# A change to a kernel

A Trainium2 kernel in Tile. Each change is traced through the code before it is run; then its result is given, and at the end why.

## The inputs

From the reference program:

~~~python
D_MODEL = 1024
BATCH = 1
SEQ = 512
DEPTH = 2
D_BRANCH = 512
M_HEADS = 4
M_HEAD_DIM = D_BRANCH // M_HEADS
M_CHUNK = 64
M_CONV = 4
R_BLOCKS = 8
R_BLOCK_DIM = D_BRANCH // R_BLOCKS
R_CONV = 4
R_C = 8.0
A_HEADS = 8
A_HEAD_DIM = D_BRANCH // A_HEADS
IDX_HEADS = 8
IDX_DIM = 64
TOPK_MAX = 256
Q_BLOCK = 128
ROPE_THETA = 10000.0
D_FF = 3 * D_MODEL
FFN_CONV = 3
EPS = 1e-6
IN_SPLITS = (
    2 * D_BRANCH,
    D_BRANCH,
    D_BRANCH,
    M_HEADS,
    M_HEADS,
    D_BRANCH,
    D_BRANCH,
    D_BRANCH,
    D_BRANCH,
    D_BRANCH,
    IDX_HEADS * IDX_DIM,
    IDX_DIM,
    IDX_HEADS,
    3 * D_MODEL,
)
N_IN = sum(IN_SPLITS)
CHUNK = 64
D_RWKV = D_MODEL // 2
HEAD_SIZE = 64
N_HEADS = D_RWKV // HEAD_SIZE
D_DECAY_LORA = max(32, int(round(1.8 * D_MODEL ** 0.5 / 32)) * 32)
D_AAA_LORA = max(32, int(round(1.8 * D_MODEL ** 0.5 / 32)) * 32)
D_MV_LORA = max(32, int(round(0.7 * D_MODEL ** 0.5 / 32)) * 32)
D_POOL = D_MODEL // 2
N_MOD = 6 * D_MODEL
def setup_inputs(seed=0):
    out = dict(first_inputs(seed))
    for name, value in second_inputs(seed + 1).items():
        if name != "x":
            out[name + "_2"] = value
    return out
def setup_inputs(seed=0):
    import zlib
    import numpy as np
    out = dict(_drawn_inputs(seed))
    spreads = {}
    factors = {'mlstm_conv_b': 5.5,
     'mlstm_i_bias': 64.0,
     'mlstm_norm': 5.305,
     'rglru_b_a': 44.713,
     'rglru_b_x': 23.775,
     'ffn_conv_b': 3.239,
     'norm_final': 2.729,
     'v_down_2': 2.987,
     'mu_v_2': 7.021,
     'w_up_2': 8.0,
     'a0_2': 8.0,
     'v0_2': 64.0,
     'v_up_2': 2.956,
     'k_k_2': 15.22,
     'k_a_2': 4.192,
     'lnx_g_2': 10.987,
     'lnx_b_2': 60.595,
     'pool_scale_2': 9.388,
     'norm_ffn': 4.118,
     'norm2_g_2': 3.491}
    for name, (base, spread) in spreads.items():
        noise = np.random.default_rng([zlib.crc32(name.encode()), seed]).standard_normal(out[name].shape)
        drawn = base * np.exp(spread * noise) if base else spread * noise
        out[name] = __import__('jax').numpy.asarray(drawn.astype(out[name].dtype))
    for name, factor in factors.items():
        out[name] = (out[name] * factor).astype(out[name].dtype)
    return out
~~~

## The kernel

This version passes the check below. Parts that the changes do not touch are left out, as marked.

~~~python
from contextlib import ExitStack, contextmanager
import ml_dtypes
import numpy as np
import concourse.bass as bass
import concourse.tile as tile
from concourse import mybir
from concourse._compat import with_exitstack
F32 = mybir.dt.float32
BF16 = mybir.dt.bfloat16
F32R = mybir.dt.float32r
I32 = mybir.dt.int32
ACTF = mybir.ActivationFunctionType
ALU = mybir.AluOpType
S = 512
DM = 1024
KD = 8
# ... lines 17 to 62 left out
VEC = {}
# ... lines 64 to 81 left out
SMALL = {}
def _small_plan():
    n = 0
    for l in range(DEPTH):
        for k, w in (("wa", 512), ("wx", 512), ("wa2", 512), ("g0", 512), ("gv", 512), ("pw", 512)):
# ... lines 87 to 89 left out
NSMALL = _small_plan()
CST = {}
def _cst_plan(block, items):
    o = 0
    for n, w in items:
        CST[n] = (block, o, o + w)
        o += w
    return o
# ... lines 98 to 105 stand in the diff
        b, lo, hi = CST[n]
        cs[b][:, lo:hi] = a
    i = np.arange(128)
    eye = np.eye(128, dtype=np.float32)
    put("ident", eye)
    put("cmask", np.where(i[:, None] <= i[None, :], 0, NEG))
    put("dmask", np.where(i[None, :] <= i[:, None], 0, NEG))
    put("ones", 1.0)
    put("bones", (i[:, None] // 64 == i[None, :] // 64).astype(np.float32))
    d = np.zeros((128, 2), np.float32)
    d[i, i // 64] = 1
    put("hsel", d)
    inv = (10000.0 ** (-np.arange(0, 64, 2) / 64)).astype(np.float32)
    put("inv", inv[i % 32][:, None])
    put("sgn", np.where(i % 64 < 32, -1.0, 1.0)[:, None])
    d = np.zeros((4, 16), np.float32)
    for g, w in enumerate(PW):
        d[g] = 1.0 / np.minimum(np.arange(1, 17), w)
    put("invc", d.reshape(1, 64))
# ... lines 125 to 138 stand in the diff
def pack(inp):
    inp = {k: np.asarray(v) for k, v in inp.items()}
    W = {}
    def fm(key, w):
        k, n = w.shape
        kt = k // 128
        if n % 128:
            w = np.concatenate([w, np.zeros((k, 128 - n % 128), w.dtype)], 1)
# ... lines 147 to 151 left out
    vec = np.zeros((128, NVEC), np.float32)
    def pv(key, a):
        lo, hi = VEC[key]
        vec[:, lo:hi] = np.ascontiguousarray(a).reshape(hi - lo, 128).T
    small = np.zeros((128, NSMALL), np.float32)
    def psm(key, a, r0=0):
        lo, hi = SMALL[key]
        small[r0:r0 + a.shape[0], lo:lo + a.shape[1]] = a
    for l in range(DEPTH):
# ... lines 161 to 163 left out
        z = np.zeros((DM, 20), np.float32)
# ... lines 165 to 178 left out
        for c in range(6):
            s = slice(c * 512, (c + 1) * 512)
# ... lines 181 to 186 left out
        ifb = np.zeros(128, np.float32)
# ... lines 188 to 199 left out
        for nm, src in (("wa", "rglru_w_a"), ("wx", "rglru_w_x")):
            lo = SMALL[nm, l][0]
            for n in range(8):
                i, e = divmod(n, 2)
                small[64 * e:64 * e + 64, lo + i * 128 + 64 * e:lo + i * 128 + 64 * e + 64] = inp[src][l, n]
# ... lines 205 to 209 left out
        mu3 = np.zeros(128, np.float32)
# ... lines 211 to 219 left out
        fm(("2g0", l), w[:, 2336:3360])
# ... lines 221 to 224 left out
        for c in range(6):
            s = slice(c * 512, min((c + 1) * 512, DFF2))
# ... lines 227 to 243 left out
        psm(("wa2", l), inp["w_up_2"][l])
        psm(("wa2", l), inp["a_up_2"][l], 64)
        psm(("g0", l), inp["g_up_2"][l][:128])
        psm(("gv", l), inp["g_up_2"][l][128:])
        if l:
            psm(("gv", l), inp["v_up_2"][l - 1], 32)
        psm(("pw", l), inp["pool_w_2"][l].transpose(1, 0, 2).reshape(128, 512))
# ... lines 251 to 253 left out
    wst = np.zeros((len(UNITS), 128, UNIT), np.float32)
# ... lines 255 to 257 left out
    return {
        "xT": np.ascontiguousarray(inp["x"][0].T),
# ... lines 260 to 262 left out
        "small": small,
# ... lines 264 to 271 left out
def kernel_body(ctx: ExitStack, tc: tile.TileContext, aps: dict, out: bass.AP, taps=None, stop=None,
                           start=None):
    nc = tc.nc
    V, A, G, T = nc.vector, nc.scalar, nc.gpsimd, nc.tensor
    taps = taps or {}
    cp = ctx.enter_context(tc.tile_pool(name="cp", bufs=1))
    wp = ctx.enter_context(tc.tile_pool(name="wp", bufs=2))
    sp = ctx.enter_context(tc.tile_pool(name="sp", bufs=4))
    cur = {n: (ctx.enter_context(tc.tile_pool(name="u" + n, bufs=b)), "u") for n, b in (("h", 16), ("v", 4))}
    dp = ctx.enter_context(tc.tile_pool(name="dp", bufs=1, space=bass.MemoryType.DRAM))
    @contextmanager
    def phase(sb, ps):
        with ExitStack() as e:
            new = {k: (e.enter_context(tc.tile_pool(name="u" + k, bufs=n)), "u") for k, n in sb.items()}
            new.update({k: (e.enter_context(tc.tile_pool(name="p" + k, bufs=n, space=bass.MemoryType.PSUM)), "p")
                        for k, n in ps.items()})
            old = dict(cur)
            cur.update(new)
            yield
            cur.clear()
            cur.update(old)
    def first_of(*tags):
        return next(t for t in tags if t in cur)
    def U(name, tag, shape=(128, 512), dt=F32):
        return cur[tag][0].tile(list(shape), dt, name=name, tag="u" + tag)
    def SM(name, n, bufs=4):
        return sp.tile([128, n], F32, name=name, tag=name, bufs=bufs)
    def MX(name, tag="lin"):
        return cur[tag][0].tile([128, 512], F32, name=name, tag="p" + tag)
# ... lines 301 to 309 left out
    def load_consts(b):
        if b == 0:
            cst[0] = cp.tile([128, NC0], F32, name="cst0")
            A.dma_start(cst[0], aps["c0"])
            return
        t = cp.tile([128, NC2 + NC3 // 2], F32, name=f"cst{b}", tag="cblk")
        n = NC1 if b == 1 else NC2 + NC3 // 2
        A.dma_start(t[:, :n], aps[f"c{b}"])
        cst[b] = t
        if b == 2:
            cst[3] = t[:, NC2:].bitcast(BF16)
# ... lines 321 to 328 stand in the diff
    def C(n, lo=0, hi=None):
        k, a, b = CST[n]
        return cst[k][:, a + lo:(b if hi is None else a + hi)]
    def VC(k, l=0):
        a, b = VEC[k, l]
        return vec[:, a:b]
    ident = C("ident")
    def split(src, nm, tag, scale=1.0, ltag=None):
        H = U(nm + "H", tag, dt=F32R)
        L = U(nm + "L", ltag or tag, dt=F32R)
        if isinstance(scale, float) and scale == 1.0:
            A.copy(H, src)
            V.tensor_sub(L, src, H.bitcast(F32))
        else:
            A.activation(H, src, ACTF.Copy if isinstance(scale, float) else ACTF.Identity, bias=0.0, scale=scale)
            V.scalar_tensor_tensor(L, src, scale, H.bitcast(F32), op0=ALU.mult, op1=ALU.subtract)
        return H, L
    def wunit(key, g, tag=None, sub=None):
# ... lines 347 to 358 left out
        with tc.high_priority(offset=300):
            for j, (h, l) in enumerate(cut):
                sl = slice(j * q, (j + 1) * q)
                A.copy(h[:, :q], raw[:, sl])
                sub(l[:, :q], raw[:, sl], h[:, :q].bitcast(F32), op=ALU.subtract)
        kc = kt // len(cut)
        def part(k, c):
            o = slice(k % kc * n + c.start, k % kc * n + c.stop)
            return [t[:, o] for t in cut[k // kc]]
        return part
    HALVES = (slice(0, S // 2), slice(S // 2, S))
    ALL = slice(0, S)
    later = []
    def run_later(n=None):
        if n and later:
            later[0][0] -= n
        while later and (n is None or later[0][0] <= 0):
# ... lines 376 to 380 left out
    def lin_fm(*a, **k):
        for _ in lin_steps(*a, **k):
            pass
    def lin_steps(key, mts, hs, evac, first=0, last=0, tag="lin", fine=0):
        kt = len(hs)
# ... lines 386 to 388 left out
        def fetch(m, tag):
            if m // gm not in units:
                units[m // gm] = wunit(key, m // gm, tag, G.tensor_tensor if fine else None)
        def part(m, ps, sl, k):
            wh, wl = units[m // gm](k, slice((m % gm) * 128, (m % gm) * 128 + 128))
            for i, (w_, h_) in enumerate(((wh, hs[k][0]), (wh, hs[k][1]), (wl, hs[k][0]))):
                T.matmul(ps[:, sl], w_, h_[:, sl], start=(k == 0 and i == 0), stop=(k == kt - 1 and i == 2))
            run_later(2 if sl is ALL else 1)
        if first:
            ps = [MX("lnt", t) for t in {"at": ("at", "at", "lin", "lin"), "T2": ("T2",) * 3,
                                         "x": ("x", "x", "x", "lin")}[first_of("at", "T2", "x")][:first]]
            for m in range(first):
                fetch(m, spare if m > 1 else None)
            for sl in HALVES:
                for m0 in range(0, first, 2):
                    for k in range(kt):
                        for m in range(m0, min(m0 + 2, first)):
                            part(m, ps[m], sl, k)
                run_later()
            for m in range(first):
                evac(m, ps[m])
                yield True
        for m in range(first, mts - last):
            units = {g: u for g, u in units.items() if g >= m // gm}
            fetch(m, None)
            ps = MX("lnt", tag)
            for k in range(kt):
# ... lines 416 to 418 left out
                if fine and k % fine == fine - 1 and k < kt - 1:
# ... lines 420 to 424 left out
        for sl in HALVES if last else ():
            for m in range(mts - last, mts):
                ps = MX("lnt", tag)
# ... lines 428 to 434 left out
    def tm_steps(key, hs, evac, first=0, fine=0):
        pts = []
        def ev(m, ps):
            t = U("vT", "v")
            A.copy(t, ps)
            pts.append(t)
        yield from lin_steps(key, 4, hs, ev, first=first, fine=fine)
        for t in range(4):
            pt = MX("vt")
            for m in range(4):
                T.transpose(pt[:, m * 128:m * 128 + 128], pts[m][:, t * 128:t * 128 + 128], ident)
# ... lines 446 to 456 left out
    def square(k, sl=ALL, g=None):
        for acc, sc in ((sums[0], 1.0),) + (((sums[1], g[:, k:k + 1]),) if g is not None else ()):
            if k == 0:
                A.activation(acc[:, sl], x[k][:, sl], ACTF.Square, scale=sc)
                continue
            sq = U("sq", "v")
            A.activation(sq[:, sl], x[k][:, sl], ACTF.Square, scale=sc)
            if k < 4 or sl is HALVES[1]:
                G.tensor_tensor(acc[:, sl], acc[:, sl], sq[:, sl], op=ALU.add)
            else:
                V.tensor_add(acc[:, sl], acc[:, sl], sq[:, sl])
    def bcast(r, dst, sl):
        dg = U("dg", "v", (128, 256))
        for t in range(2):
            V.tensor_scalar(dg[:, t * 128:(t + 1) * 128], ident, r[:, t:t + 1], None, op0=ALU.mult)
        R = MX("R", first_of("pb", "ch", "nm"))
        T.matmul(R[:, sl], C("ones"), dg, start=True, stop=True)
        A.copy(dst[:, sl], R[:, sl])
    def rms_finish(sl, twice=False):
        ms = MX("ms", first_of("pb", "ch", "nm"))
# ... lines 477 to 493 left out
    def normed(g, shift=None):
        hs = [(U("hH", "h", dt=F32R), U("hL", "h", dt=F32R)) for _ in range(KD)]
        def half(sl):
            for k in range(KD):
                h = U("hn", "v", (128, 256))
                V.scalar_tensor_tensor(h, x[k][:, sl], g[:, k:k + 1], sums[0][:, sl], op0=ALU.mult, op1=ALU.mult)
                H, L = hs[k][0][:, sl], hs[k][1][:, sl]
# ... lines 501 to 511 left out
    ready = []
    D1, D2, D3, D4 = 4, 12, 10, 12
    def norm_halves(name, l):
        fused = (name, l) == ("mix2", 0)
        st = [rms_finish(sl, fused) for sl in HALVES]
        half = []
        def spread():
            next(st[0])
            half.append(final_norm(VC("fin")) if name == "final" else normed(*gain_shift(name, l)))
            half[0](HALVES[0])
# ... lines 522 to 542 left out
    def taps_conv(ps, taps_w, bias, nt, tag="v"):
        y = U("cv", tag)
        A.activation(y, ps, ACTF.Identity, bias=bias, scale=taps_w[nt - 1])
# ... lines 546 to 555 left out
    def together(*gens):
        for _ in both(*gens):
            pass
    def lent(gen, n):
        for _ in range(n):
            if next(gen, gen) is gen:
                return
            yield
# ... lines 564 to 566 left out
    def merge_steps(key_g, key_b, l, hs, ys, merged, tag, ytag, fine=0):
# ... lines 568 to 593 left out
        A.dma_start(pi32, bass.AP(tensor=aps["pos"].tensor, offset=aps["pos"].offset, ap=[[0, 128], [1, S]]))
# ... lines 595 to 619 left out
    def rope(q, n, o, ps=None):
# ... lines 621 to 703 left out
    def mlstm(smt, l, q, k, v, mo, ya):
# ... lines 705 to 710 left out
        A.activation(af[r], smt[rf], ACTF.Abs, bias=ifb[rf], scale=1.0)
        A.activation(af[r], af[r], ACTF.Exp, scale=-1.0)
        A.activation(af[r], af[r], ACTF.Ln, bias=1.0)
        ls = U("ls", "t")
        V.tensor_scalar(ls[r], smt[rf], ifb[rf], 0.0, op0=ALU.add, op1=ALU.min)
        V.tensor_sub(ls[r], ls[r], af[r])
        ip = U("ip", "t")
        V.tensor_scalar(ip[r], smt[r], ifb[r], None, op0=ALU.add)
# ... lines 719 to 721 left out
        V.tensor_tensor_scan(m[r], ls[r], ip[r], 0.0, op0=ALU.add, op1=ALU.max)
# ... lines 723 to 725 left out
        A.activation(T1[rf], m[r], ACTF.Exp, scale=-1.0)
# ... lines 727 to 730 left out
        col = SM("mcol", 4 * 36, 1).rearrange("p (t c) -> p t c", t=4)
        A.copy(col, tp.rearrange("p (t c) -> p t c", t=4)[:, :, 64:100])
        for h in range(4):
# ... lines 734 to 753 left out
            st = SM("bst", 24, 2).rearrange("p (t c) -> p t c", t=4)
# ... lines 755 to 783 left out
    def rglru(l, xc, gl):
# ... lines 785 to 787 left out
        spl, t0, hb = tmp[:, 0:4], tmp[:, 4:8], tmp[:, 8:16]
        lam = VC("lam", l)
        A.activation(t0, lam, ACTF.Abs)
        A.activation(t0, t0, ACTF.Exp, scale=-1.0)
        A.activation(t0, t0, ACTF.Ln, bias=1.0)
        V.tensor_scalar(spl, lam, -1.0, 0.0, op0=ALU.mult, op1=ALU.max)
        V.tensor_add(spl, spl, t0)
        V.tensor_scalar(spl, spl, 2.0, None, op0=ALU.mult)
# ... lines 796 to 798 left out
        for nm in ("wa", "wx"):
            wax[nm] = U("sw" + nm, "t")
            lo = SMALL[nm, l][0]
# ... lines 802 to 847 left out
    def add1(m, ps, sl=ALL):
# ... lines 849 to 851 left out
        def f(m, ps, sl=ALL):
# ... lines 853 to 857 left out
    def mix1(l):
        hs = ready.pop()
        tap(f"h{l}", [h for h, _ in hs])
        v = []
        def ev_v(t, ps):
            vt = U("v", "fd")
            A.copy(vt, ps)
            v.append(vt)
        lin_tm(("av", l), hs, ev_v, first=4)
# ... lines 867 to 869 left out
        lin_fm(("sm", l), 1, hs, lambda m, ps: A.copy(smt, ps))
        tp = MX("wt")
        for t in range(4):
            T.transpose(tp[:, t * 128:t * 128 + 128], smt[:, t * 128:t * 128 + 128], ident)
        wcol = SM("wcol", 48, 1).rearrange("p (t c) -> p t c", t=4)
        A.copy(wcol, tp.rearrange("p (t c) -> p t c", t=4)[:, :, 64:76])
# ... lines 876 to 879 left out
        lin_fm(("qi", l), 4, hs, rope_ev(qi, "qi", "fd"))
        lin_fm(("aq", l), 4, hs, rope_ev(q, "q", "fd"))
        lin_fm(("ak", l), 4, hs, rope_ev(k, "k", "fd"))
# ... lines 883 to 885 left out
        def ev_qk(m, ps):
            y = taps_conv(ps, [cw[:, t * 8 + m:t * 8 + m + 1] for t in range(4)], cb[:, m:m + 1], 4)
            s = U("qk", "fm")
            A.activation(s, y, ACTF.Tanh, scale=0.5)
            V.scalar_tensor_tensor(s, s, 1.0, y, op0=ALU.add, op1=ALU.mult)
            qk.append(s)
        def ev_mv(t, ps):
            vt = U("mv", "fm", (128, 4, 129))
            A.copy(vt[:, :, :128], ps.rearrange("p (h d) -> p h d", h=4))
            G.memset(vt[:, :, 128:129], 1.0)
            mv.append(vt)
        def ev_mo(m, ps):
            t = U("mo", "fm")
            A.activation(t, ps, ACTF.Tanh, scale=0.5)
            mo.append(t)
        def beside():
            yield from lin_steps(("qk", l), 8, hs, ev_qk, fine=1)
            yield from tm_steps(("mv", l), hs, ev_mv, fine=1)
            yield from lin_steps(("mo", l), 4, hs, ev_mo, fine=1)
        together(dsa(q, k, v, qi, kid, wcol, yc), beside())
# ... lines 906 to 909 left out
        def ev_rx(m, ps):
            xc.append(taps_conv(ps, [rcw[:, t * 4 + m:t * 4 + m + 1] for t in range(4)], rcb[:, m:m + 1], 4, "fd"))
        def ev_rg(m, ps):
            gl.append(U("rg", "fd"))
            A.copy(gl[m], ps)
        def beside():
            yield from lin_steps(("rx", l), 4, hs, ev_rx, fine=2)
            yield from lin_steps(("rg", l), 4, hs, ev_rg, fine=2)
        together(mlstm(smt, l, qk[:4], qk[4:], mv, mo, ya), beside())
# ... lines 919 to 923 left out
        together(rglru(l, xc, gl), merge_steps("g2", "br2", l, hs, [(y, 1.0) for y in yc], merged, "fd", "fd", 2))
        tap(f"yb{l}", gl)
        merge("g0", "br0", l, hs, [(y, mnh[:, i:i + 1]) for i, y in enumerate(ya)], merged, "fd", "fd")
        merge("g1", "br1", l, hs, [(y, 1.0) for y in gl], merged, "fd", "fm")
        mhl = [split(t, "m", "fd", 0.5) for t in merged]
        lin_fm(("out", l), 8, mhl, finishing(8, add1, "ffn1", l), last=4)
        tap(f"xm{l}", x)
        endstage(f"xm{l}")
    def ffn1(l):
        hs = ready.pop()
# ... lines 934 to 942 left out
        ffn(l, hs, [4] * 6, ("fg%d", "fu%d", "fd%d"), glu, add1, ("mix1", l + 1) if l < DEPTH - 1 else ("mix2", 0))
        tap(f"xf{l}", x)
        endstage(f"xf{l}")
    def final_norm(g):
        def half(sl):
            for k in range(KD):
                V.scalar_tensor_tensor(x[k][:, sl], x[k][:, sl], g[:, k:k + 1], sums[0][:, sl], op0=ALU.mult,
# ... lines 950 to 952 left out
    mods = [cp.tile([128, 48], F32, name=f"mod{l}") for l in range(DEPTH)]
    gains = [cp.tile([128, 16], F32, name=f"gain{l}") for l in range(DEPTH)]
    csilu = cp.tile([128, 8], F32, name="csilu")
    ada_todo = [(l, g) for l in range(DEPTH) for g in range(12)]
    def ada_step():
        l, g = ada_todo.pop(0)
        if (l, g) == (0, 0):
            ct = U("ctanh", "ada")[:, 0:8]
            A.activation(ct, VC("c"), ACTF.Tanh, scale=0.5)
# ... lines 962 to 971 left out
        pm = MX("pm")
        for n in range(4):
            T.transpose(pm[:, n * 128:n * 128 + 128], acc[:, n * 128:n * 128 + 128], ident)
        m = mods[l][:, g * 4:g * 4 + 4]
        V.reduce_sum(m, pm.rearrange("p (n k) -> p n k", n=4), axis=mybir.AxisListType.X)
# ... lines 977 to 981 left out
    def small(nm, l, tag):
        t = U("sm_" + nm, tag)
        lo = SMALL[nm, l][0]
        nc.sync.dma_start(t, aps["small"][:, lo:lo + 512])
        return t
    vfd = dp.tile([4, 128, 512], F32, name="vfd")
    def upd(md, o):
        def f(m, ps, sl=ALL):
# ... lines 990 to 992 left out
    def mix2(l):
        md = mods[l]
        hs = ready.pop()
        fused = l == 0
        vf, y = x[:4], x[4:]
        mu = VC("mu", l)
        om = SM("om", 15, 1)
        V.tensor_scalar(om, mu, -1.0, 1.0, op0=ALU.mult, op1=ALU.add)
        def shift(y_, ps, c):
            A.activation(y_, ps, ACTF.Identity, bias=0.0, scale=om[:, c:c + 1])
            V.scalar_tensor_tensor(y_[:, 1:], ps[:, :S - 1], mu[:, c:c + 1], y_[:, 1:], op0=ALU.mult, op1=ALU.add)
        def shift_ev(lst, c0, nm, tag):
            def ev(m, ps):
                lst.append(U(nm, tag))
# ... lines 1007 to 1013 stand in the diff
            A.activation(ss[i][:n], ss[i][:n], ACTF.Tanh, scale=0.5)
            V.tensor_scalar(ss[i][:n], ss[i][:n], 0.5, 0.5, op0=ALU.mult, op1=ALU.add)
# ... lines 1016 to 1022 stand in the diff
            ps = ps or MX("lo", tag)
            n, lo, hi = rows[nm]
            T.matmul(ps, wsm[n][lo:hi, i * 128:i * 128 + 128], src[lo:hi], start=start, stop=stop)
            return ps
        for k in range(KD):
# ... lines 1028 to 1034 stand in the diff
            yield from rw.prep(p)
            while len(rr) <= p:
# ... lines 1037 to 1051 stand in the diff
            z = U("z", "v")
            A.copy(z, ps)
            cs = U("cs", "v")
            V.tensor_tensor_scan(cs, C("ones")[:, 0:1].to_broadcast([128, S]), z, 0.0, op0=ALU.mult, op1=ALU.add)
            d = U("d", "v")
            V.tensor_mul(d[:, :win], cs[:, :win], C("invc", g * 16, g * 16 + win))
            V.tensor_sub(d[:, win:], cs[:, win:], cs[:, :S - win])
            V.tensor_sub(d[:, :win], d[:, :win], z[:, :win])
            V.scalar_tensor_tensor(d[:, win:], d[:, win:], 1.0 / win, z[:, win:], op0=ALU.mult, op1=ALU.subtract)
            def project():
                p2 = MX("p2")
                T.matmul(p2, pwt[:, g * 128:g * 128 + 128], d, start=True, stop=True)
                t = U("yb2", "f")
                A.copy(t, p2)
                yb.append(t)
            soon.append(project)
        merged = [None] * 8
        psc = VC("ps", l)
        gt1 = []
        def ev_g1(m, ps):
            gt1.append(U("gt1", "bk"))
            A.activation(gt1[m], ps, ACTF.Tanh, scale=0.5)
        def ev_b1(m, ps):
            merged[m] = U("mg", "f")
            V.scalar_tensor_tensor(merged[m], gt1[m], 1.0, ps, op0=ALU.add, op1=ALU.mult)
        def beside():
# ... lines 1078 to 1087 stand in the diff
        yb = [split(t, "y", "f", psc[:, i:i + 1]) for i, t in enumerate(yb)]
# ... lines 1089 to 1103 stand in the diff
            nc.sync.dma_start(x[k], xd[k])
        def ev_b0(m, ps):
            t = U("mt", "f")
            V.scalar_tensor_tensor(t, gt0[m], 1.0, ps, op0=ALU.add, op1=ALU.mult)
            G.tensor_tensor(merged[m], merged[m], t, op=ALU.add)
        lin_fm(("2pr0", l), 8, yhl, ev_b0, tag="T2")
        mhl = [split(t, "m", "bk", 0.5, "ar") for t in merged]
        lin_fm(("2out", l), 8, mhl, finishing(8, upd(md, 16), "ffn2", l), last=4)
        tap(f"2xm{l}", x)
        endstage(f"2xm{l}")
    def ffn2(l):
        md = mods[l]
        hs = ready.pop()
# ... lines 1117 to 1120 left out
                V.tensor_mul(y, y, ps_u)
                return y, 1.0
            return fin
        ffn(l, hs, [4] * 5 + [2], ("2fg%d", "2fu%d", "2fd%d"), glu, upd(md, 40), ("mix2", l + 1) if l < DEPTH - 1 else ("final", 0))
        tap(f"2xf{l}", x)
    def c4(t):
        return t.rearrange("p (c t) -> p c t", c=4)
    def msk(n, hi=128):
# ... lines 1129 to 1142 stand in the diff
            ps = lora("wup", ss[0], p)
            lw = U("lw", "f")
            A.activation(lw, ps, ACTF.Tanh, bias=hb[:, p:p + 1], scale=0.5)
            G.tensor_scalar(lw, lw, -0.5 * EXP_HALF, -0.5 * EXP_HALF, op0=ALU.mult, op1=ALU.add)
            Lc = U("Lc", "f")
            V.tensor_tensor_scan(Lc, C("cs"), lw, 0.0, op0=ALU.mult, op1=ALU.add)
            yield
            ps = lora("aup", ss[0], p)
            a = U("a", "f")
            A.activation(a, ps, ACTF.Tanh, bias=hb[:, 4 + p:5 + p], scale=0.5)
            kcol = VC("kk", l)[:, p:p + 1]
            sq = U("ksq", "f")
            A.activation(sq, kf[p], ACTF.Square, scale=kcol)
            yield
            n2 = MX("n2", "ch")
            for t in range(4):
                T.matmul(n2[:, 2 * t:2 * t + 2], sq[:, t * 128:t * 128 + 128], C("hsel"), start=True, stop=True)
# ... lines 1160 to 1165 left out
            A.copy(rb, rn.unsqueeze(2).to_broadcast([128, 8, 64]))
            yield
            Rn = MX("Rn", "ch")
            for t in range(4):
                T.transpose(Rn[:, t * 128:t * 128 + 128], rb[:, 2 * t:2 * t + 2].rearrange("p h d -> p (h d)"), ident)
            kk = U("kkn", "f")
            V.scalar_tensor_tensor(kk, kf[p], kcol, Rn, op0=ALU.mult, op1=ALU.mult)
            k2 = U("k2", "f")
            A.activation(k2, a, ACTF.Identity, bias=self.ka[:, 4 + p:5 + p], scale=self.ka[:, p:p + 1])
            G.tensor_tensor(k2, k2, kf[p], op=ALU.mult)
# ... lines 1176 to 1179 left out
            A.activation(Wi, Lc, ACTF.Exp, scale=-1.0)
            G.tensor_tensor(Lc, Lc, lw, op=ALU.subtract)
            A.activation(Lc, Lc, ACTF.Exp)
            V.scalar_tensor_tensor(a, a, 1.0, kk, op0=ALU.add, op1=ALU.mult)
            G.tensor_copy(self.wc[:, :, p], W.rearrange("p (c t) -> p c t", c=NC)[:, :, RWC - 1])
            yield
            for q in range(2):
                hs_ = slice(q * 256, q * 256 + 256)
                bk = U("bk", "bk", (128, 4, 2, 64))
                V.scalar_tensor_tensor(bk[:, :, 0], c4(a[:, hs_]), 0.5, c4(Wi[:, hs_]), op0=ALU.mult, op1=ALU.mult)
                V.tensor_mul(bk[:, :, 1], c4(k2[:, hs_]), c4(Wi[:, hs_]))
                ar = U("ar", "ar", (128, 4, 2, 64))
                V.tensor_mul(ar[:, :, 0], c4(Lc[:, hs_]), c4(kk[:, hs_]))
                self.BK.append(bk)
                self.AR.append(ar)
            self.W.append(W)
            self.k2.append(k2)
        def prep_r(self, p):
            rr = self.rr[p]
            for q in range(2):
                hs_ = slice(q * 256, q * 256 + 256)
                V.tensor_mul(self.AR[2 * p + q][:, :, 1], c4(self.W[p][:, hs_]), c4(rr[:, hs_]))
            V.scalar_tensor_tensor(rr, rr, VC("rk", self.l)[:, p:p + 1], self.k2[p], op0=ALU.mult, op1=ALU.mult)
        def bonus(self, p):
            l, vf = self.l, self.vf
            bp = MX("bp", "ch")
            T.matmul(bp, C("bones"), self.rr[p], start=True, stop=True)
            if l:
                ps = self.lora("vup", self.ss[2], p, tag="ch")
                sv = U("sv", "v")
                A.activation(sv, ps, ACTF.Tanh, bias=self.hb[:, 8 + p:9 + p], scale=0.5)
                dv = U("dv", "v")
                nc.sync.dma_start(dv, vfd[p])
                V.tensor_sub(dv, dv, vf[p])
                V.scalar_tensor_tensor(sv, sv, 1.0, dv, op0=ALU.add, op1=ALU.mult)
                V.scalar_tensor_tensor(vf[p], sv, 0.5, vf[p], op0=ALU.mult, op1=ALU.add)
            else:
                nc.sync.dma_start(vfd[p], vf[p])
            V.tensor_mul(self.y[p], vf[p], bp)
            A.activation(self.y[p], self.y[p], ACTF.Identity, bias=VC("lb", l)[:, p:p + 1])
        def begin(self):
            self.sbd = [t.rearrange("p (q h v) -> p q h v", q=4, h=2) for t in sums]
# ... lines 1222 to 1305 stand in the diff
                st = self.st
                q, cc = c // 4, c % 4
                if e == 0:
                    vt = MX("vt", "ch")
                    for p in range(4):
                        T.transpose(vt[:, p * 128:p * 128 + 128], vf[p][:, c * 64:c * 64 + 128], ident)
                    vts = U("vts", "f")
                    A.copy(vts, vt)
                    yps = MX("yp", "ch")
# ... lines 1315 to 1346 stand in the diff
                    sn = MX("sn", "ch")
                    for p in range(4):
                        for h in range(2):
                            T.matmul(sn[64 * h:64 * h + 64, p * 64:p * 64 + 64], BKT[p, c][:, 64 * h:64 * h + 64],
                                     uv[:, p, h], start=True, stop=True)
                    snv = sn[:, :256].rearrange("p (q v) -> p q v", q=4)
                    new = sbd[c % 2]
                    for h in range(2):
                        r = slice(64 * h, 64 * h + 64)
                        if old is None:
                            V.tensor_copy(new[r, :, h], snv[r])
                        else:
                            V.tensor_add(new[r, :, h], snv[r], swd[r])
                    st = self.st = new
                yield
                for p in range(4):
                    if old is not None:
                        T.matmul(yps[64 * e:64 * e + 64, p * 128:p * 128 + 128], AR[2 * p + q][:, cc, 1],
# ... lines 1365 to 1371 stand in the diff
                    for h in range(2):
                        r = slice(64 * h, 64 * h + 64)
                        V.tensor_mul(swd[r], st[r, :, h], wc[r, c + 1].unsqueeze(2).to_broadcast([64, 4, 64]))
                if e:
                    yv = yps.rearrange("p (h v) -> p h v", h=8)
                    bs = SM("gst", 48, 2).rearrange("p (h c) -> p h c", h=8)
                    mv = SM("gmv", 16, 2).rearrange("p (h c) -> p h c", h=8)
# ... lines 1379 to 1385 left out
                    V.tensor_sub(yn, yv, mv[:, :, 0:1].to_broadcast([128, 8, 64]))
                    V.tensor_mul(yn, yn, rs.unsqueeze(2).to_broadcast([128, 8, 64]))
                    yield
                    yt = MX("ytt", "ch")
                    for p in range(4):
                        T.transpose(yt[:, p * 128:p * 128 + 128], yn[:, 2 * p:2 * p + 2].rearrange("p h v -> p (h v)"),
                                    ident)
# ... lines 1393 to 1397 left out
    try:
        ps_f = dict(lin=4, nm=1, x=3)
        load_consts(1)
        with phase(dict(rope=2), {}):
            for l in range(DEPTH):
                with phase(dict(fd=20, sc=3, rl=2, t=8, fm=16), dict(lin=3, pv=1, pb=2, at=2)):
                    if l == 0:
                        halves = norm_halves("mix1", 0)
                        for sl, half in zip(HALVES, halves):
                            for k in range(KD):
                                square(k, sl)
                            half()
                            if sl is HALVES[0]:
                                run_later()
                    mix1(l)
                with phase(dict(c=20, ada=4, y=8, e=16), ps_f):
                    ffn1(l)
# ... lines 1415 to 1421 stand in the diff
                if l == DEPTH - 1:
                    run_later()
    except Stop:
        pass
def kernel(**inputs):
    import concourse.bacc as _bacc
    import concourse.tile as _tile
# ... lines 1429 to 1434 left out
    out = nc.dram_tensor("out_0_dram", (DM, S), F32, kind="ExternalOutput").ap()
# ... lines 1436 to 1438 left out
    return np.ascontiguousarray(r.results[0]["out_0_dram"].T)[None]
~~~

## The check

Each version is built for the chip and then run in the instruction-level simulator with its race detector on. The run must end, and the outputs must be finite and agree with the reference within bounds. A version can fail by a data race, a semaphore race, a deadlock, NaN or inf, wrong values, a read of memory that it has not written, or a refusal by the build. The simulator fills memory that was never written with NaN and refuses most reads of bytes that still belong to an earlier tile. Tile gives a tile its slot at its first write; tiles of one tag take their slots in the order in which the code first writes them, while other ready work may be reordered; a deadlock over slots is found when the kernel is built. The race detector takes semaphore waits and drains, with what follows from them, as order. Queue order serves between TensorE's matmuls and transposes, except in the row-tile case below; on another engine it does not order a compute instruction's write after an earlier compute instruction's read, whatever the distance. It also counts as data races, when nothing orders them, two engines on one PSUM bank and 32-partition quadrant, reads included; two matmuls from different row tiles of one tiling mode into one bank and quadrant; and two Pool instructions in which different Q7 cores both read or both write the same 16 partitions, the cores being counted from each operand's start partition. A wait on an engine's compute instruction covers its earlier compute instructions. Most reads of SBUF or PSUM bytes last written under another tensor's name are refused, padding included.

## Change 1, to the kernel above

~~~diff
--- before.py
+++ after.py
@@ -98,8 +98,7 @@
 NC0 = _cst_plan(0, (("ident", 128), ("ones", 128)))
 NC1 = _cst_plan(1, (("cmask", 128), ("dmask", 128), ("inv", 1), ("sgn", 1)))
 NC2 = _cst_plan(2, (("bones", 128), ("hsel", 2), ("invc", 64)))
-NC3 = _cst_plan(3, (("mA", 128), ("lv1t", 32), ("lv2", 128), ("lv4", 128), ("lv8", 128), ("lv16", 128),
-                    ("bd", 128), ("eye", 32), ("cs", 512)))
+NC3 = _cst_plan(3, (("mA", 128), ("cs", 512)))
 def consts():
     cs = [np.zeros((128, n), np.float32) for n in (NC0, NC1, NC2, NC3)]
     def put(n, a):
@@ -125,14 +124,6 @@
     s, t = i[:, None] % 64, i[None, :64]
     st = (s < t).astype(np.float32)
     put("mA", np.concatenate([st, (s <= t).astype(np.float32)], 1))
-    row, col = i[:, None], i[None, :]
-    put("bd", (row // 32 == col // 32).astype(np.float32))
-    put("eye", (row % 32 == col[:, :32]).astype(np.float32))
-    for b in (2, 4, 8, 16):
-        m = (row // (2 * b) == col // (2 * b)) & (row // b % 2 == 1) & (col // b % 2 == 0)
-        put("lv%d" % b, m.astype(np.float32))
-    row = row % 32
-    put("lv1t", ((row // 2 == col // 2) & (row % 2 == 0) & (col % 2 == 1))[:, :32].astype(np.float32))
     put("cs", np.where(np.arange(512) % RWC == 0, 0.0, 1.0)[None])
     half = cs[3].astype(ml_dtypes.bfloat16).view(np.float32)
     return cs[0], cs[1], np.concatenate([cs[2], half], 1)
@@ -321,8 +312,10 @@
     load_consts(0)
     vec = cp.tile([128, NVEC], F32, name="vec")
     A.dma_start(vec, aps["vec"])
-    x = [cp.tile([128, S], F32, name=f"x{k}") for k in range(KD)]
-    sums = [cp.tile([128, S], F32, name=f"sums{k}") for k in range(2)]
+    x2 = [cp.tile([128, 2 * S], F32, name=f"x{k}") for k in range(KD // 2)]
+    x = [t[:, i * S:i * S + S] for t in x2 for i in range(2)]
+    sums2 = cp.tile([128, 2 * S], F32, name="sums")
+    sums = [sums2[:, i * S:i * S + S] for i in range(2)]
     for sl in (slice(0, S // 2), slice(S // 2, S)):
         for k in range(KD):
             nc.sync.dma_start(x[k][:, sl], aps["xT"][k * 128:(k + 1) * 128, sl])
@@ -1007,7 +1000,7 @@
                 shift(lst[m], ps, c0 + m)
             return ev
         ss, rr, kf = [], [], []
-        lin_fm(("2s", l), 3, hs, shift_ev(ss, 12, "ss", "s"), first=3)
+        lin_fm(("2s", l), 3, hs, shift_ev(ss, 12, "ss", "f"), first=3)
         A.activation(ss[0][0:64], ss[0][0:64], ACTF.Tanh)
         for i in (1, 2):
             n = 128 if i == 1 else 32
@@ -1016,7 +1009,7 @@
         hb = SM("h2b", 12, 1)
         for i, n in enumerate(("w0", "a0", "v0")):
             V.tensor_scalar(hb[:, 4 * i:4 * i + 4], VC(n, l), 0.5, None, op0=ALU.mult)
-        wsm = {n: small(n, l, "w") for n in ("wa2", "gv")}
+        wsm = {}
         rows = {"wup": ("wa2", 0, 64), "aup": ("wa2", 64, 128), "gup0": ("g0", 0, 128), "gup1": ("gv", 0, 32),
                 "vup": ("gv", 32, 64)}
         def lora(nm, src, i, ps=None, start=True, stop=True, tag="T2"):
@@ -1028,7 +1021,7 @@
             if fused:
                 V.scalar_tensor_tensor(x[k], x[k], VC("nfin")[:, k:k + 1], sums[1], op0=ALU.mult, op1=ALU.mult)
             nc.sync.dma_start(xd[k], x[k])
-        rw = Rwkv(l, ss, rr, kf, vf, y, lora, hb)
+        rw = Rwkv(l, ss, rr, kf, vf, y, lora, hb, x2[3])
         def preps(p):
             while len(kf) <= p:
                 yield
@@ -1037,15 +1030,14 @@
                 yield
             rw.prep_r(p)
         def kr():
+            wsm.update({n: small(n, l, "f") for n in ("wa2", "gv")})
             yield from lin_steps(("2k", l), 4, hs, shift_ev(kf, 4, "kf", "f"), fine=2)
             yield from lin_steps(("2r", l), 4, hs, shift_ev(rr, 0, "rr", "f"), fine=2)
         together(kr(), *[preps(p) for p in range(4)])
-        rw.begin()
         def ev_vf(m, ps):
             shift(vf[m], ps, 8 + m)
             rw.bonus(m)
-        together(rw.invert(0), rw.invert(1), lin_steps(("2v", l), 4, hs, ev_vf, fine=2))
-        pwt = small("pw", l, "w")
+        pwt = small("pw", l, "f")
         yb = []
         def ev_p(g, ps):
             win = PW[g]
@@ -1078,10 +1070,13 @@
             yield from lin_steps(("2p", l), 4, hs, ev_p, fine=2)
             tap(f"2yb{l}", yb)
             yield from lin_steps(("2g1", l), 8, hs, ev_g1, fine=2)
+        together(rw.invert(), lin_steps(("2v", l), 4, hs, ev_vf, fine=2))
+        rw.begin()
         NQ = S // (2 * RWC)
         fill = beside()
+        together(rw.ready(0), lent(fill, 3))
         for Q in range(NQ - 1):
-            together(rw.invert(2 * Q + 2), rw.chain(Q), rw.invert(2 * Q + 3), lent(fill, 16))
+            together(rw.chain(Q), rw.ready(Q + 1), lent(fill, 15))
         for _ in fill:
             pass
         run_soon()
@@ -1089,15 +1084,17 @@
         together(rw.chain(NQ - 1), lin_steps(("2pr1", l), 8, yb, ev_b1, fine=2))
         gt0 = []
         def ev_g0(m, ps):
-            gt0.append(U("gt0", "H"))
+            gt0.append(U("gt0", "f"))
             A.activation(gt0[m], ps, ACTF.Tanh, scale=0.5)
-        wsm["g0"] = small("g0", l, "w")
-        for p in range(4):
-            gp = lora("gup0", ss[1], p, stop=False)
-            lora("gup1", ss[2], p, ps=gp, start=False)
-            V.tensor_mul(y[p], y[p], gp)
+        wsm["g0"] = small("g0", l, "f")
+        def gate():
+            for p in range(4):
+                yield
+                gp = lora("gup0", ss[1], p, stop=False, tag="ch")
+                lora("gup1", ss[2], p, ps=gp, start=False)
+                V.tensor_mul(y[p], y[p], gp)
+        together(lin_steps(("2g0", l), 8, hs, ev_g0, fine=4), gate())
         tap(f"2ya{l}", y)
-        lin_fm(("2g0", l), 8, hs, ev_g0, tag="T2")
         yhl = [split(t, "y", "h") for t in y]
         endstage(f"2mix{l}")
         for k in range(KD):
@@ -1129,14 +1126,14 @@
         return C(n)[:hi].unsqueeze(1).to_broadcast([hi, 4, CST[n][2] - CST[n][1]])
     class Rwkv:
         NC = S // RWC
-        def __init__(self, l, ss, rr, kf, vf, y, lora, hb):
+        def __init__(self, l, ss, rr, kf, vf, y, lora, hb, room):
             self.l, self.ss, self.rr, self.kf, self.vf, self.y, self.lora, self.hb = l, ss, rr, kf, vf, y, lora, hb
             self.AR, self.BK, self.W, self.k2 = [], [], [], []
             self.ka = SM("ka", 8, 2)
             V.tensor_scalar(self.ka[:, 0:4], VC("ka", l), 0.5, None, op0=ALU.mult)
             V.tensor_scalar(self.ka[:, 4:8], VC("ka", l), -0.5, 1.0, op0=ALU.mult, op1=ALU.add)
             self.wc = SM("wc", self.NC * 4, 2).rearrange("p (c q) -> p c q", c=self.NC)
-            self.AH, self.BKT, self.TT = {}, {}, {}
+            self.AH, self.BKT, self.room = {}, {}, room
             self.st = None
         def prep(self, p):
             l, ss, kf, lora, hb, NC = self.l, self.ss, self.kf, self.lora, self.hb, self.NC
@@ -1222,84 +1219,80 @@
             self.swd = U("swd", "f", (128, 4, 64))
             for t in self.sbd:
                 G.memset(t.rearrange("p q h v -> p (q h v)"), 0.0)
-        def invert(self, c):
-            AR, BK, wc = self.AR, self.BK, self.wc
-            ab = U("ab", "f", (128, 4, 32))
-            corner = U("abc", "f", (128, 4, 32))
-            for h in range(2):
-                am = c4(MX("am", "T2"))
-                r = slice(64 * h, 64 * h + 64)
+        def invert(self):
+            AR, BK, NC = self.AR, self.BK, self.NC
+            src = sums2.rearrange("q (t x) -> q t x", t=32)
+            for c in range(NC):
+                for h in range(2):
+                    am = c4(MX("am", "T2"))
+                    r = slice(64 * h, 64 * h + 64)
+                    for p in range(4):
+                        T.matmul(am[:, p], BK[2 * p + c // 4][r, c % 4].rearrange("p s t -> p (s t)"),
+                                 AR[2 * p + c // 4][r, c % 4].rearrange("p s t -> p (s t)"), start=True, stop=True)
+                    ah = self.AH[c, h] = U("ah", "f", (128, 4, 128))
+                    V.tensor_mul(ah, am, msk("mA"))
+                    for e in range(2):
+                        A.activation(src[64 * h + 32 * e:64 * h + 32 * e + 32, :, 4 * c:4 * c + 4],
+                                     ah[32 * e:32 * e + 32, :, 32 * e:32 * e + 32].rearrange("s p t -> s t p"),
+                                     ACTF.Copy, scale=-1.0)
+                yield
+            V.transpose(self.room, sums2)
+            Tn = self.room.rearrange("q (t s) -> q t s", t=32)
+            V.memset(self.room[:, ::33], 1.0)
+            for j in range(1, 31):
+                n = 31 - j
+                m = U("tm", "f")[:, :n * j].rearrange("q (t s) -> q t s", t=n)
+                V.tensor_tensor(m, Tn[:, j + 1:, j:j + 1].to_broadcast([128, n, j]),
+                                Tn[:, j:j + 1, :j].to_broadcast([128, n, j]), op=ALU.mult)
+                V.tensor_add(Tn[:, j + 1:, :j], Tn[:, j + 1:, :j], m)
+                if j % 4 == 0:
+                    yield
+            V.transpose(sums2, self.room)
+            for c in range(NC):
+                for h in range(2):
+                    for e in range(2):
+                        cp_ = (A.copy, G.tensor_copy)[e]
+                        cp_(self.AH[c, h][32 * e:32 * e + 32, :, 32 * e:32 * e + 32].rearrange("s p t -> s t p"),
+                            src[64 * h + 32 * e:64 * h + 32 * e + 32, :, 4 * c:4 * c + 4])
+                if c % 2:
+                    yield
+        def ready(self, Q):
+            BK, wc = self.BK, self.wc
+            tn = U("tn", "f", (128, 16, 32))
+            X = U("X", "f", (128, 16, 32))
+            px = MX("px", "T2").rearrange("p (q c) -> p q c", q=16)
+            up, lo = slice(0, 32), slice(32, 64)
+            four = [(2 * e + h, self.AH[2 * Q + e, h]) for e in range(2) for h in range(2)]
+            for i, ah in four:
+                V.transpose(tn[up, 4 * i:4 * i + 4], ah[up, :, up])
+            yield
+            for i, ah in four:
                 for p in range(4):
-                    T.matmul(am[:, p], BK[2 * p + c // 4][r, c % 4].rearrange("p s t -> p (s t)"),
-                             AR[2 * p + c // 4][r, c % 4].rearrange("p s t -> p (s t)"), start=True, stop=True)
-                ah = U("ah", "H", (128, 4, 128))
-                V.tensor_mul(ah, am, msk("mA"))
-                for e in range(2):
-                    (A.copy if e else V.tensor_copy)(ab[64 * h + 32 * e:64 * h + 32 * e + 32],
-                                                     ah[32 * e:32 * e + 32, :, 32 * e:32 * e + 32])
-                A.copy(corner[64 * h:64 * h + 32], ah[0:32, :, 32:64])
+                    T.matmul(px[lo, 4 * i + p], ah[up, p, lo], tn[up, 4 * i + p], start=True, stop=True)
+            A.copy(X[lo], px[lo])
+            yield
+            for e in range(2):
+                c = 2 * Q + e
+                bt = c4(MX("bt", "T2"))
+                b2 = U("b2", "f", (128, 4, 128))
                 for p in range(4):
-                    self.AH[p, c, h] = ah[:, p]
-                yield
-            def spread(t):
-                return t.unsqueeze(2).to_broadcast([128, 4, 4, 32])
-            def blocks(n):
-                return C(n).rearrange("p (g c) -> p g c", g=4).unsqueeze(1).to_broadcast([128, 4, 4, 32])
-            def q32(t):
-                return t[:, :128].rearrange("p (q c) -> p q c", q=4)
-            tt = U("ttm", "f", (128, 4, 32))
-            tn = U("tnm", "f", (128, 4, 32))
-            V.tensor_mul(tt, ab, msk("lv1t"))
-            V.tensor_sub(tt, msk("eye"), tt)
-            V.transpose(tn, tt)
-            abd = U("abd", "f", (128, 4, 4, 32))
-            V.tensor_mul(abd, spread(ab), blocks("bd"))
-            abd = abd.rearrange("p q g c -> p q (g c)")
-            yield
-            for b in (2, 4, 8, 16):
-                px = MX("px", "T2").rearrange("p (q g c) -> p q g c", q=4, g=4)
+                    A.activation(b2[:, p], BK[2 * p + c // 4][:, c % 4].rearrange("p s t -> p (s t)"), ACTF.Copy,
+                                 scale=wc[:, c, p:p + 1])
+                    T.transpose(bt[:, p], b2[:, p], ident)
+                bkt = U("bkt", "f", (128, 4, 128))
+                A.copy(bkt, bt)
                 for p in range(4):
-                    T.matmul(px[:, p], abd[:, p], spread(tn)[:, p], start=True, stop=True)
-                X = U("X", "f", (128, 4, 4, 32))
-                V.tensor_mul(X, px, blocks("lv%d" % b))
-                X = X.rearrange("p q g c -> p q (g c)")
-                yield
-                p2 = MX("p2", "T2").rearrange("p (q g c) -> p q g c", q=4, g=4)
+                    self.BKT[p, c] = bkt[:, p]
+                yield
+            p2 = MX("p2", "T2").rearrange("p (q c) -> p q c", q=16)
+            for i, ah in four:
                 for p in range(4):
-                    T.matmul(p2[:, p], X[:, p], spread(tt)[:, p], start=True, stop=True)
-                V.tensor_sub(tt, tt, p2[:, :, 0])
-                V.transpose(tn, tt)
-                yield
-            TT = U("TT", "H", (128, 4, 4, 32))
-            G.tensor_tensor(TT, spread(tt), blocks("bd"), op=ALU.mult)
-            TT = TT.rearrange("p q g c -> p q (g c)")
-            px, X = q32(MX("px", "T2")), U("X", "f", (128, 4, 32))
-            up, lo = [slice(64 * h, 64 * h + 32) for h in range(2)], [slice(64 * h + 32, 64 * h + 64) for h in range(2)]
-            for h in range(2):
-                for p in range(4):
-                    T.matmul(px[lo[h], p], corner[up[h], p], tn[up[h], p], start=True, stop=True)
-                A.copy(X[lo[h]], px[lo[h]])
-            yield
-            bt = c4(MX("bt", "T2"))
-            b2 = U("b2", "f", (128, 4, 128))
-            for p in range(4):
-                A.activation(b2[:, p], BK[2 * p + c // 4][:, c % 4].rearrange("p s t -> p (s t)"), ACTF.Copy,
-                             scale=wc[:, c, p:p + 1])
-                T.transpose(bt[:, p], b2[:, p], ident)
-            bkt = U("bkt", "H", (128, 4, 128))
-            A.copy(bkt, bt)
-            yield
-            p2 = q32(MX("p2", "T2"))
-            for h in range(2):
-                for p in range(4):
-                    T.matmul(p2[up[h], p], X[lo[h], p], tt[lo[h], p], start=True, stop=True)
-                A.activation(TT[up[h], :, lo[h]], p2[up[h]], ACTF.Copy, scale=-1.0)
-            yield
-            for p in range(4):
-                self.TT[p, c] = TT[:, p]
-                self.BKT[p, c] = bkt[:, p]
+                    T.matmul(p2[up, 4 * i + p], X[lo, 4 * i + p], ah[lo, p, lo], start=True, stop=True)
+            for i, ah in four:
+                A.activation(ah[up, :, lo], p2[up, 4 * i:4 * i + 4], ACTF.Copy, scale=-1.0)
+            yield
         def chain(self, Q):
-            AR, AH, BKT, TT, wc, vf, y = self.AR, self.AH, self.BKT, self.TT, self.wc, self.vf, self.y
+            AR, AH, BKT, wc, vf, y = self.AR, self.AH, self.BKT, self.wc, self.vf, self.y
             sbd, swd, NC = self.sbd, self.swd, self.NC
             for e in range(2):
                 c = 2 * Q + e
@@ -1315,32 +1308,29 @@
                     yield
                 uv = U("uv", "f", (128, 4, 2, 64))
                 A.copy(uv[64:128], vts[64 * e:64 * e + 64].rearrange("p (q h d) -> p q h d", q=4, h=2))
-                R = MX("Rp", "ch")
+                yield
+                R = MX("R", "ch")
+                for p in range(4):
+                    if st is not None:
+                        T.matmul(R[0:64, p * 128:p * 128 + 128], AR[2 * p + q][:, cc, 0],
+                                 st[:, p].rearrange("p h v -> p (h v)"), start=True, stop=False)
+                    for h in range(2):
+                        o = (2 * p + h) * 64
+                        T.matmul(R[0:64, o:o + 64], AH[c, h][64:128, p, 0:64], uv[64:128, p, h], start=(st is None),
+                                 stop=(st is None or h == 1))
+                Rs = U("Rs", "f", (128, 4, 2, 64))
+                Rv = R[0:64].rearrange("p (q h v) -> p q h v", q=4, h=2)
+                A.activation(Rs[0:64, 0:2], Rv[:, 0:2], ACTF.Copy, scale=-1.0)
+                V.tensor_scalar(Rs[0:64, 2:4], Rv[:, 2:4], -1.0, None, op0=ALU.mult)
+                yield
+                up_ = MX("up", "ch")
                 for p in range(4):
                     for h in range(2):
                         o = (2 * p + h) * 64
-                        T.matmul(R[0:64, o:o + 64], AH[p, c, h][64:128, 0:64], uv[64:128, p, h], start=True, stop=True)
-                Rs = U("Rs", "f", (128, 4, 64))
-                Rv = R[0:64].rearrange("p (q h v) -> p q h v", q=4, h=2)
-                for h in range(2):
-                    A.activation(Rs[64 * h:64 * h + 64], Rv[:, :, h], ACTF.Copy, scale=-1.0)
-                yield
-                if st is not None:
-                    R = MX("Ra", "ch")
-                    for p in range(4):
-                        T.matmul(R[0:64, p * 128:p * 128 + 128], AR[2 * p + q][:, cc, 0],
-                                 st[:, p].rearrange("p h v -> p (h v)"), start=True, stop=True)
-                    Rv = R[0:64].rearrange("p (q h v) -> p q h v", q=4, h=2)
-                    for h in range(2):
-                        r = slice(64 * h, 64 * h + 64)
-                        V.tensor_sub(Rs[r], Rs[r], Rv[:, :, h])
-                    yield
-                up_ = MX("up", "ch")
-                for p in range(4):
-                    T.matmul(up_[:, p * 64:p * 64 + 64], TT[p, c], Rs[:, p], start=True, stop=True)
-                upv = up_[:, :256].rearrange("p (q v) -> p q v", q=4)
-                A.copy(uv[0:64, :, 0], upv[0:64])
-                V.tensor_copy(uv[0:64, :, 1], upv[64:128])
+                        T.matmul(up_[0:64, o:o + 64], AH[c, h][0:64, p, 0:64], Rs[0:64, p, h], start=True, stop=True)
+                upv = up_[0:64].rearrange("p (q h v) -> p q h v", q=4, h=2)
+                A.copy(uv[0:64, 0:2], upv[:, 0:2])
+                V.tensor_copy(uv[0:64, 2:4], upv[:, 2:4])
                 yield
                 old = st
                 if c < NC - 1:
@@ -1365,7 +1355,7 @@
                                  old[:, p].rearrange("p h v -> p (h v)"), start=True, stop=False)
                     for h in range(2):
                         o = yps[64 * e:64 * e + 64, (2 * p + h) * 64:(2 * p + h) * 64 + 64]
-                        T.matmul(o, AH[p, c, h][:, 64:128], uv[:, p, h], start=(old is None),
+                        T.matmul(o, AH[c, h][:, p, 64:128], uv[:, p, h], start=(old is None),
                                  stop=(old is None or h == 1))
                 yield
                 if c < NC - 2:
@@ -1415,7 +1405,7 @@
         load_consts(2)
         tap("mods", mods)
         for l in range(DEPTH):
-            with phase(dict(bk=8, ar=8, s=3, w=2, H=11, f=19), dict(lin=2, T2=3, ch=3)):
+            with phase(dict(bk=8, ar=8, f=35), dict(lin=2, T2=3, ch=3)):
                 mix2(l)
             with phase(dict(c=20, y=8, e=16), ps_f):
                 ffn2(l)
~~~

### Trace

1. The diff in order, without judgement.
- The constant plan drops the `lv*`, `bd` and `eye` masks. Block 3 becomes `mA` 128 plus `cs` 512.
- `x` becomes halves of four [128,1024] tiles `x2`, and `sums` becomes halves of `sums2`.
- `ss` goes to tag `f`. `wsm` is filled inside `kr()`, also in tag `f`.
- `Rwkv` receives `room = x2[3]`.
- `begin()` moves after the new `together(rw.invert(), lin_steps(("2v", l), ...))`.
- `ready(0)` runs before the chains, and each `chain(Q)` but the last runs beside `ready(Q + 1)`.
- `gt0` and `g0` go to tag `f`. The gate becomes a generator using tag `ch`.
- `invert` is rewritten as one batched inversion of 32x32 blocks. `ready` builds the corner and `BKT`.
- `chain` uses `AH[c, h]` directly, with a `[0:64]` result in `R` and `up`.
- The phase pools become bk=8, ar=8, f=35.

2. Constants: do any removed names remain? The printed methods of `Rwkv` use only `mA`, `ident`, `hsel`, `bones`, `cs`. The 640 block-3 columns are even, so the bf16 pairs pack into 320 words. This closes.

3. Space: before, the phase held 8+8+3+2+11+19 = 51 tiles of 2 KiB. After, it holds 8+8+35 = 51. The `x2` and `sums2` tiles have the same total bytes as before. The constant block shrinks. No growth arises.

4. Shapes of the batched inversion. `src` is `[128, 32, 32]` over `sums2`. For c=0 columns x=0..3 are written, for c=4 columns 16..19, for c=7 columns 28..31. Each (h, e) fills its own partitions at 64h+32e, so all four quadrants and all 1024 columns are written before `V.transpose(self.room, sums2)`. Both sides start on quadrant boundaries, and these are one-input ScalarE operations. The old `sums[1]` values are last needed in the fused scaling of `x[k]`, which is coded earlier.

5. The arithmetic. The block transpose gives `Tn[x, t, s] = -L[t, s]`. `[::33]` hits 0, 33, ..., 1023, which is 32 diagonal entries. For j=1, n=30, and rows 2..31 get `T[i,1]*T[1,0]` in column 0. For j=15, n=16 and the product takes 240 columns. For j=30, n=1 and row 31 is finished. Row j is final before its step, and column j still holds `-L[i,j]` at step j. The recurrence is the inverse of I+L, provided nothing else writes `Tn`.

6. Who else owns the bytes of `room`? `x2[3]` holds `x[6]` and `x[7]`. In `mix2`, `vf, y = x[:4], x[4:]`, so these are `y[2]` and `y[3]`. `nc.sync.dma_start(xd[k], x[k])` saves the residual first, so the old contents may be lost. The question is when `y[2]` and `y[3]` are next written.

7. The writer is `ev_vf`, which calls `rw.bonus(m)`. That executes `V.tensor_mul(self.y[p], vf[p], bp)` and an in-place activation with the `lb` bias. It runs in `lin_steps(("2v", l), ...)`, inside the same `together` as `rw.invert()`. Tile orders such accesses by the order of the code, so this is no race. The emission order decides which value survives.

8. Count the rounds. `invert` yields 8 times in the c loop. On its 9th advance it transposes into `room` and does j=1..4. The 10th does 5..8, the 11th 9..12, the 12th 13..16, the 15th 25..28, and the 16th does 29, 30 and `V.transpose(sums2, self.room)`. With kt=8 and fine=2, `lin_steps` passes `k % fine == fine - 1 and k < kt - 1` at k=1, 3, 5. That gives three pauses and then the evacuation, about four advances per m. Evacuations therefore fall near advances 4, 8, 12 and 16 for m=0..3. The bodies of `both` and of lines 420 to 424 are left out; one advance for each generator per round is what `together` with the polling `preps` loops suggests.

9. m=0 and m=1 write `x[4]` and `x[5]`, outside `room`. For m=2, near round 12, `bonus(2)` writes all 512 columns of `x[6]`, which are `Tn` rows t=0..15. The inversion has by then finished roughly j=16. Does anything rebuild those rows? Later steps write only rows j+1 and up, at least 18, so the bonus values stay. The transpose at round 16 copies them into `sums2`. The copies then place them in `AH[c, h][32e.., :, 32e..]` as the rows of the inverse for t=0..15. For m=3, near round 16, `invert` is listed first, so its transpose back precedes `bonus(3)`.

10. Could the four-per-m count be wrong enough to save it? `bonus(2)` would have to fall at or after the 16th advance, while the whole 2v call takes about 16. A shift by one or two rounds leaves it within 9..15. Before round 9 the transpose in would instead destroy `y[2]`, also a wrong value.

11. The remaining places. In `ready`, `px[lo]` has operands on partitions 0..31 and `p2[up]` on 32..63, but they write partitions 32..63 and 0..31, so different quadrants. In `chain`, `R` opens its 128-column groups one after another, so a later start clears bits of finished columns only, as the Trainium skill's PSUM page describes has_written. `begin()` memsets `sums2` after the inverse has been read out.

12. Tag `f`: during the inversion it holds 2 `ss`, 2 weights (`gv` and `pwt`), 4 `rr`, 16 `ah` and a few `tm`, below 35. At the last chain four `ah` remain live beside 8 split `yb` and 8 `merged`, again below 35. No cycle shows in the printed lines.

13. Weighing. The build and ordering places close. The forecast is that the bonus for head pair 2 overwrites half of the inversion scratch, all of it finite and ordered, so the triangular inverses and then the output disagree with the reference. The residual doubt is the unprinted scheduling in `both`.

Verdict before the run: it gives wrong values (chance of passing: 17 in 100).

### Result

The version produced NaN or inf.

~~~text
NonfiniteError: gst_20979 has 60 nonfinite elements, 7.8125%
~~~

## Trying a fix

Step 9 found the fault; step 13 expected finite errors. In gst_20979, 60 elements are 7.8125% of 768, or 128 by 6: likely some rows of one head's statistics overflowing after corrupted `AH` drives `chain`. The repair here keeps `bonus(2)` and `bonus(3)` off `room` until `invert` ends.

~~~diff
--- before.py
+++ after.py
@@ -1037,5 +1037,6 @@
         def ev_vf(m, ps):
             shift(vf[m], ps, 8 + m)
-            rw.bonus(m)
+            if m < 2:
+                rw.bonus(m)
         pwt = small("pw", l, "f")
         yb = []
@@ -1072,4 +1073,6 @@
             yield from lin_steps(("2g1", l), 8, hs, ev_g1, fine=2)
         together(rw.invert(), lin_steps(("2v", l), 4, hs, ev_vf, fine=2))
+        for m in (2, 3):
+            rw.bonus(m)
         rw.begin()
         NQ = S // (2 * RWC)
~~~

The first two bonuses write `x[4]` and `x[5]`, outside `room`. The last two are now emitted after the final transpose has read `room`, whatever the pacing of `both`. Two `rr` tiles live longer: with 2 `ss`, 2 weights, 4 `rr` and 16 `ah` the count stays below 35. The remaining risk is a fault hidden behind the nonfinite values, such as a race at the Pool copies that start on partition 32. Chance of passing: 69 in 100.

The patched version passed the check.

The pass bears out that the late bonuses were the fault: the patch cures it and keeps the batched inversion in `x2[3]`. In the order of the code, `bonus(2)` and `bonus(3)` are no longer interleaved with `invert`. Deferring `bonus(2)` alone was not tested; step 9 places `bonus(3)` after the transpose back anyway, by a pacing that rests on left-out lines. How many rows overflowed stays open. The patched version was not run on a chip. No other printed place needs the same mend.

## Why change 1 failed

The rule comes from the code: a buffer that holds live scratch must not receive another value until its last reader has been issued. Tile keeps colliding accesses in the order in which the code emits them, so it prevents the race but preserves the wrong value.

Before the change, `invert` worked in its own pool tiles, such as `tt`, `tn` and `TT`, and never in `x`. `rw.bonus(m)` could therefore fill `y[m]` at any round of the shared `together`.

The corrupted block then enters the chain in every chunk, and its result feeds the state. Repeated growth until the normalization statistics overflow is the likely end; the exact interleaving and the first overflow are not shown.

On a chip. Tile orders the colliding accesses, so the wrong data flow belongs to the program, and a chip would compute from the same corrupted block (not run).

The trace in hindsight. The cause was found in steps 6 to 9; the kind of failure was missed. Step 13 calls the result "all of it finite", and no step checked magnitudes.

Step 9 stopped at `AH[c, h]`. Following it through `T.matmul(up_[0:64, o:o + 64], AH[c, h][0:64, p, 0:64], Rs[0:64, p, h], ...)`, the `sn` update and eight chunks shows a feedback product. Its factor is no longer a unit triangular inverse. The bonus data carries the `lb` bias, by its name `lnx_b_2` (the packing line is not printed), which the inputs scale by 60.595. That path made overflow a live outcome.

Steps 8 to 10 place `bonus(2)` near round 12 from an estimated yield pattern. The `invert` rounds recount correctly, but the placing of the bonus is only likely. If it lands earlier, though after the transpose into `room`, the recurrence itself multiplies bonus values, another route to growth that step 9 did not weigh. The patched version does not depend on that placing, because it emits both late bonuses after the whole `together`.

To carry over. When scratch is aliased onto a tensor that a concurrent generator writes, check the writers first. Then follow the corrupted value through every recurrence it enters before calling the outcome finite.
